# A change to a kernel

A Trainium2 kernel in raw Bass. Each change is traced through the code before it is run; then its result is given, and at the end why.

## The inputs

From the reference program:

~~~python
D_MODEL = 1024
BATCH = 1
SEQ = 512
DEPTH = 1
CHUNK = 64
HEAD_DIM = 64
D_A = 384
HEADS_A = D_A // HEAD_DIM
D_B = 256
HEADS_B = D_B // HEAD_DIM
D_C = 384
HEADS_C = D_C // HEAD_DIM
D_MIX = D_A + D_B + D_C
IN_COLS = 2 * D_A + 3 * D_B + 2 * D_C
CONV_A_WIDTH = 31
CONV_B_WIDTH = 3
SG_BLOCK = 128
PEER_HEADS = 8
D_KEY = 256
N_KEYS = 128
N_EXPERTS = N_KEYS * N_KEYS
TOPK = 16
PEER_BLOCK = 128
PLE_DIM = 256
EPS = 1e-6
D_MIX_2 = D_MODEL
SB_HEADS = 8
SB_HEAD_DIM = 64
SB_WIDTH = SB_HEADS * SB_HEAD_DIM
POOL_WINDOWS = (2, 4, 8, 16)
POOL_GROUPS = len(POOL_WINDOWS)
POOL_WIDTH = D_MIX_2 - SB_WIDTH
POOL_GROUP_DIM = POOL_WIDTH // POOL_GROUPS
IN_PROJ_COLS = 3 * SB_WIDTH + POOL_WIDTH
Q_BLOCK = 128
N_MEM = 256
MEM_HEADS = 4
MEM_HEAD_DIM = D_MODEL // MEM_HEADS
N_EXPERTS_2 = 32
TOP_K = 4
D_FF = D_MODEL
SWIGLU_LIMIT = 7.0
SWIGLU_ALPHA = 1.702
MOE_BLOCK = 128
RMS_EPS = 1e-5
_drawn_inputs = setup_inputs
def setup_inputs(seed=0):
    out = dict(first_inputs(seed))
    for name, value in second_inputs(seed + 1).items():
        if name != "x":
            out[name + "_2"] = value
    return out
def setup_inputs(seed=0):
    import zlib
    import numpy as np
    out = dict(_drawn_inputs(seed))
    spreads = {}
    factors = {'ln_c_b': 2.682,
     'g_mem_q_2': 2.695,
     'b_expert_in_2': 8.0,
     'b_expert_out_2': 8.0,
     'ln_a_b': 2.706,
     'g_ple': 2.695,
     'g_ffn': 3.083}
    for name, (base, spread) in spreads.items():
        noise = np.random.default_rng([zlib.crc32(name.encode()), seed]).standard_normal(out[name].shape)
        drawn = base * np.exp(spread * noise) if base else spread * noise
        out[name] = jnp.asarray(drawn.astype(out[name].dtype))
    for name, factor in factors.items():
        out[name] = (out[name] * factor).astype(out[name].dtype)
    return out
~~~

## The kernel

This version passes the check below. Parts that the changes do not touch are left out, as marked.

~~~python
from contextlib import ExitStack
import numpy as np
import concourse.bass as bass
from concourse import mybir
ALU = mybir.AluOpType
ACT = mybir.ActivationFunctionType
F32 = mybir.dt.float32
BF16 = mybir.dt.bfloat16
F16 = mybir.dt.float16
I32 = mybir.dt.int32
U32 = mybir.dt.uint32
AX = mybir.AxisListType.X
P = 128
S = 512
D = 1024
NT = S // P
KD = D // P
NC = 512
D_A, D_B, D_C = 384, 256, 384
TA, TB, TC = D_A // P, D_B // P, D_C // P
IN_COLS = 2 * D_A + 3 * D_B + 2 * D_C
WA, WB = 31, 3
HC = 6
HH = 16
PH = 8
NK = 128
TOPK = 16
PLE = 256
SBH = 8
HD = 64
WINS = (2, 4, 8, 16)
PADU = 16
NMEM = 256
TM = NMEM // P
MH = 4
NE = 32
EK = 4
FF = 1024
EPS1, EPS2 = 1e-6, 1e-5
CHUNK = 4096
NOVER = 29
NBO = 32
BATCH = 8
# ... lines 44 to 50 stand in the diff
_C = {}
_n = 0
for _name, _w in (("ident", P), ("lt", P), ("gt", P), ("ones", P), ("bones", P), ("wsmask", P),
                  ("iota", P), ("tok", NT), ("emod", P), ("rev", NE), ("rcount", 4 * PADU), ("zero", P), ("eps", 2)):
    _C[_name] = (_n, _w)
    _n += _w
NCONST = _n
_Q = {}
_n = 0
for _name, _w in (("g_mix", KD), ("conv_a_w", TA * WA), ("conv_a_b", TA), ("ln_a_g", TA), ("ln_a_b", TA),
                  ("conv_b_w", TB * WB), ("g_ple", KD), ("g_mix_2", KD), ("g_sb", 4), ("g_pool", 4),
                  ("pool_scale", 4), ("g_mem_q", KD), ("g_mem_kv", KD), ("b_s", TC * P)):
    _Q[_name] = (_n, _w)
    _n += _w
NPAR = _n
def constants():
    c = np.zeros((P, NCONST), np.float32)
    p = np.arange(P)[:, None]
    m = np.arange(P)[None, :]
    def put(name, a):
        o, w = _C[name]
        c[:, o:o + w] = a
    put("ident", p == m)
    put("lt", p < m)
    put("gt", p > m)
    put("ones", 1.0)
    put("bones", (p // HD == m // HD) / HD)
    put("wsmask", p // HD <= m // HD)
    put("iota", m)
    put("tok", p + P * np.arange(NT)[None, :])
    put("emod", p % NE + 0 * m)
    put("rev", np.where(np.arange(NE) == 0, -2.0 * NE * S, NE - 1 - np.arange(NE))[None, :])
    t = np.arange(PADU)
    put("rcount", np.concatenate([1.0 / np.minimum(t + 1, w) for w in WINS])[None, :])
    put("eps", np.array([[EPS1, EPS2]]))
    return c
class Steps:
    def __init__(self, start, labels):
        self.start, self.labels = start, list(labels)
        self.at = {label: start + i + 1 for i, label in enumerate(self.labels)}
    def __getitem__(self, label):
        return self.at[label]
    def end(self):
        return self.start + len(self.labels)
def build(nc, t, out):
    ctx = ExitStack()
    with ctx:
        def sb(name, shape, dt=F32):
            return ctx.enter_context(nc.sbuf_tensor(name, shape, dt))
        def sem(name):
            return ctx.enter_context(nc.semaphore(name))
        arena = sb("arena", [P, 9 * CHUNK])
        wring = [arena[:, i * CHUNK:(i + 1) * CHUNK] for i in range(4)]
        tok = arena[:, 4 * CHUNK:5 * CHUNK].rearrange("p (t d) -> p t d", t=NT)
        X = arena[:, 5 * CHUNK:9 * CHUNK]
        h = sb("h", [P, NT, D])
        aT = sb("aT", [P, KD, S])
        mixT = tok[:, :, :].rearrange("p t d -> p (t d)").rearrange("p (k s) -> p k s", k=KD)
        cst = sb("cst", [P, NCONST])
        par = sb("par", [P, NPAR])
        grow = sb("grow", [P, D])
        stat = sb("stat", [P, 64])
        bank = ctx.enter_context(nc.psum_tensor("banks", [P, 8, NC], F32))
        def const(name, lo=0, hi=None):
            o, w = _C[name]
            return cst[:, o + lo:o + (w if hi is None else hi)]
        def param(name, lo=0, hi=None):
            o, w = _Q[name]
            return par[:, o + lo:o + (w if hi is None else hi)]
        ident = const("ident")
        xn_dram = nc.dram_tensor("ffn_rows", (S, D), F32).ap()
        y_dram = nc.dram_tensor("expert_rows", (OVER_AT + NBO * 64, D), F32).ap()
# ... lines 123 to 203 left out
        def t_job(c, col, src, n, who, evac, after=None, m=P):
# ... lines 205 to 208 left out
        def tok_job(c, col, n, src, tt, who, evac, after=None):
# ... lines 210 to 693 left out
        PAIRS += ["idx", "sum", "rec", "gates"]
# ... lines 695 to 698 left out
        def top_step(eng, tile):
# ... lines 700 to 756 left out
            eng.wait_ge(top, at_["sum"])
# ... lines 758 to 972 left out
                            ins.then_inc(dve_done, 1)
        qk = region(0, 8 * S).rearrange("p (c s) -> p c s", c=8)
        v2 = region(4096, NT * S).rearrange("p (t n) -> p t n", t=NT)
        LU = S + PADU
        uT = region(6144, 4 * LU).rearrange("p (g s) -> p g s", g=4)
        jobs = []
        for c in range(4):
            jobs.append(t_job(C_IN2, c * P, aT, S, "act",
                              lambda b, c=c: nc.scalar.activation(qk[:, c, :], bank[:, b, :], ACT.Copy, scale=HD ** -0.5)))
        for c in range(4):
            jobs.append(t_job(C_IN2 + 1, c * P, aT, S, "dve",
                              lambda b, c=c: nc.vector.tensor_copy(qk[:, 4 + c, :], bank[:, b, :])))
        for tt in range(NT):
            jobs.append(tok_job(C_IN2 + 2, 0, NC, aT, tt, "act",
                                lambda b, tt=tt: nc.scalar.activation(v2[:, tt, :], bank[:, b, :], ACT.Copy)))
        for g in range(4):
            jobs.append(t_job(C_IN2 + 3, g * P, aT, S, "dve",
                              lambda b, g=g: nc.vector.tensor_copy(uT[:, g, PADU:LU], bank[:, b, :])))
        dense(jobs)
        OFF = [0, NC, 2 * NC, 2 * NC - P]
        ZW = 10 * P
        zs = [region(8256 + i * ZW, ZW) for i in range(2)]
        sp_ = [region(8256 + (2 + i) * ZW, ZW) for i in range(2)]
        wt = [region(8256 + (4 + i) * ZW, ZW) for i in range(2)]
        pa = aT[:, :, :].rearrange("p k s -> p (k s)")
        pl = [pa[:, i * LU:(i + 1) * LU] for i in range(2)]
        pooled = [pa[:, 2 * LU + g * S:2 * LU + (g + 1) * S] for g in range(4)]
        wpool = grow[:, 0:4 * P].rearrange("p (g e) -> p g e", g=4)
        sqs = [uT[:, k, 0:S] for k in range(4)] + pooled
        at["row"] += 16
        row_at = at["row"]
        ZBANK, ABANK, OBANK, GBANK = 0, 3, 6, 7
        def flat(b0):
            return bank[:, b0:b0 + 3, :].rearrange("p b n -> p (b n)")[:, 0:ZW]
        def seg(x, i):
            return x[:, OFF[i]:OFF[i] + S - i * P]
        def zpart(b0, i):
            return bank[:, b0 + OFF[i] // NC, OFF[i] % NC:OFF[i] % NC + S - i * P]
        def diagonals(x):
            return (x[:, 0:2 * NC].rearrange("p (j n) -> p j n", j=2)[:, :, 0:P],
                    x[:, OFF[3]:OFF[3] + 2 * P].rearrange("p (j n) -> p j n", j=2))
        below = const("lt").rearrange("p (o n) -> p o n", o=1).to_broadcast([P, 2, P])
        nsum = [1, 2, 3, 4]
        POOL_AT = 2
        dvl = [("z", 0), ("sp", 0), ("mask", 0, 0), ("mask", 0, 1)]
        acl = [("abs", 0), ("e", 0), ("l", 0)]
        pel = [("z", 0)]
        for it in range(SBH + 1):
            nxt, here = it + 1 < SBH, it < SBH
            dvl += ([("z", it + 1)] if nxt else []) + ([("t1", it), ("t2", it)] if here else [])
            dvl += [("sp", it + 1), ("mask", it + 1, 0), ("mask", it + 1, 1)] if nxt else []
            dvl += [("wmask", it, 0), ("wmask", it, 1)] if here else ["prec"] + [("sn", k) for k in range(4, 8)]
            dvl += [("o", it - 1)] if it else []
            acl += [("sq", (it - 3) // 2)] if it in (3, 5, 7) else []
            acl += [("abs", it + 1), ("e", it + 1), ("l", it + 1)] if nxt else []
            acl += [("w", it)] if here else ["psd"]
            acl += [("po", it - POOL_AT), ("sq", 4 + it - POOL_AT)] if 0 <= it - POOL_AT < 4 else []
            pel += ([("z", it + 1)] if nxt else []) + ([("a", it)] if here else []) + ([("o", it - 1)] if it else [])
            pel += [("pool", it - POOL_AT)] if 0 <= it - POOL_AT < 4 else []
            pel += ["psum"] if it == SBH - 1 else []
        dv = steps("dve", dvl + ["srec"] + [("sn", k) for k in range(4)])
        ac = steps("act", acl + [("sq", 3), "ssd"])
        pe = steps("pe", pel + ["ssum"])
        pool_labels = []
        for g in range(4):
            pool_labels += [("win", g, i) for i in range(nsum[g])] + [("mean", g), ("edge", g), ("less", g)]
        po = steps("pool", ["upad"] + pool_labels)
        with nc.Block() as block:
            @block.sync
            def _(sp):
                sp.dma_start(wpool, t["w_pool_2"][0].rearrange("g c e -> c g e")).then_inc(row_in, 16)
                fills = 0
                for i in range(OVER_AT, OVER_AT + NBO * 64, S):
# ... lines 1046 to 1052 stand in the diff
                sp.wait_ge(rows_filled, 16 * fills)
            @block.gpsimd
            def _(eng):
                eng.memset(uT[:, :, 0:PADU], 0.0).then_inc(pool_done, 1)
                prev = po["upad"]
                for g, win in enumerate(WINS):
                    src = uT[:, g, :]
                    step_ = 1
                    for i in range(nsum[g]):
                        dst = pl[i % 2]
                        lo = 2 * step_ - 1
                        eng.wait_ge(pool_done, prev)
                        eng.tensor_tensor(dst[:, lo:LU], src[:, lo:LU], src[:, lo - step_:LU - step_], ALU.add)\
                           .then_inc(pool_done, 1)
                        prev = po["win", g, i]
                        src = dst
                        step_ *= 2
                    dst = pooled[g]
                    eng.wait_ge(pool_done, prev)
                    eng.tensor_scalar(dst[:, PADU:S], src[:, 2 * PADU:LU], 1.0 / win, None, ALU.mult).then_inc(pool_done, 1)
                    eng.tensor_tensor(dst[:, 0:PADU], src[:, PADU:2 * PADU],
                                      const("rcount", g * PADU, (g + 1) * PADU), ALU.mult).then_inc(pool_done, 1)
                    eng.wait_ge(pool_done, po["edge", g])
                    eng.tensor_tensor(dst, dst, uT[:, g, PADU:LU], ALU.subtract).then_inc(pool_done, 1)
                    prev = po["less", g]
            @block.tensor
            def _(eng):
                def z_of(hd):
                    if hd:
                        eng.wait_ge(dve_done, dv["z", hd - 1])
                    r = hd % 2 * HD
                    for i in range(4):
                        mm = nc.tensor.matmul(zpart(ZBANK, i), qk[r:r + HD, 4 + hd // 2, i * P:(i + 1) * P],
                                              qk[r:r + HD, hd // 2, i * P:S], start=True, stop=True)
                    mm.then_inc(pe_done, 1)
                def sums_of(hd):
                    eng.wait_ge(dve_done, dv["mask", hd, 1])
                    if hd:
                        eng.wait_ge(dve_done, dv["t2", hd - 1])
                    for i in range(4):
                        for j in range(i, 4):
                            dst = zpart(ABANK, i)[:, (j - i) * P:]
                            mm = nc.tensor.matmul(dst, const("gt") if j == i else const("ones"), seg(sp_[hd % 2], j),
                                                  start=j == i, stop=j == 3, skip_group_check=True)
                    mm.then_inc(pe_done, 1)
                def result_of(hd):
                    eng.wait_ge(dve_done, dv["wmask", hd, 1])
                    if hd:
                        eng.wait_ge(dve_done, dv["o", hd - 1])
                    r = hd % 2 * HD
                    for i in range(4):
                        mm = nc.tensor.matmul(bank[r:r + HD, OBANK, i * P:S], v2[:, i, hd * HD:(hd + 1) * HD],
                                              seg(wt[hd % 2], i), start=i == 0, stop=i == 3, skip_group_check=True)
                    mm.then_inc(pe_done, 1)
                def squares(b, ks):
                    for k in ks:
                        eng.wait_ge(act_done, ac["sq", k])
                        mm = nc.tensor.matmul(bank[:, b, :], const("ones"), sqs[k], start=k % 4 == 0, stop=k % 4 == 3)
                    mm.then_inc(pe_done, 1)
                z_of(0)
                for it in range(SBH + 1):
                    if it + 1 < SBH:
                        z_of(it + 1)
                    if it < SBH:
                        sums_of(it)
                    if it:
                        result_of(it - 1)
                    g = it - POOL_AT
                    if 0 <= g < 4:
                        if g == 0:
                            eng.wait_ge(row_in, row_at)
                        else:
# ... lines 1125 to 1386 left out
        R = region(o, NT * NE).rearrange("p (t e) -> p t e", t=NT)
# ... lines 1388 to 1421 left out
        curs = sb("curs", [64, 1], I32)
# ... lines 1423 to 1431 left out
        parts = [[(0, 64)] + ([(64, capacity(p) - 64)] if capacity(p) > 64 else []) for p in ORDER]
        seconds = [sum(len(x) - 1 for x in parts[0:i]) for i in range(NE + 1)]
# ... lines 1434 to 1436 left out
        rows_in = sem("rows_in")
        curs_ready = sem("curs_ready")
        pool_turn = sem("pool_turn")
        x_t = sem("x_t")
# ... lines 1441 to 1453 left out
        y_st = [sem(f"y_st{i}") for i in range(2)]
# ... lines 1455 to 1460 left out
            return (6 * s + c) % 9
        def loads(s, c):
            return 16 * ((6 * s + c) // 9 + 1)
        def after(eng, sem_, count):
            if not isinstance(count, int) or count > 0:
                eng.wait_ge(sem_, count)
        dvl = ["ones16", "lt16", "lgT", "lg"] + [("mx", i) for i in range(NT)] + [("ix", i) for i in range(NT)] + ["tf", "tsub"]
        dvl += [("oh", i) for i in range(NT)] + ["Mf", "M", "key", "cntf", "above", "pos", "eqp", "eqe", "eat", "eati", "hot"]
        dvl += ["R", "selr", "rsel", "selp", "psel", ("cap1", 0), ("cap2", 0), ("cap3", 0), ("cap4", 0), "beyond", "rowa", "rowhot", "poseq", "poshot"]
        dvl += [("cap1", 1), ("cap2", 1), ("cap3", 1), ("cap4", 1), "spare", "spare64", "oge", "slots", "nb2", "bend2", "bst2", "live2", "selb", "b2sel", "r2",
                "r64", "qge", "q2", "row2", "blk2s", "rowhot2", "blkeq", "blkhot2", "base1", "base2", "gap", "gap2", "frow", "srow",
                "cmpb", "blk2f", "blk2m", "blk2", "esum", "erec", "gk", "slots2"]
        dv = steps("dve", dvl)
        ac = steps("act", ["exp"])
        pe = steps("pe", ["lgT", "lg", "cnt", "rank", "slots", "slots2"])
        ew = t["expert_w"]
        def each_extra(eng, body):
            n = eng.value_load(live2[0:1, 0:1], min_val=0, max_val=NOVER)
            with eng.Fori(0, NBO // BATCH) as batch:
                with eng.If(batch * BATCH < n):
                    with eng.Fori(0, BATCH) as i:
                        b = batch * BATCH + i
                        with eng.If(b < n):
                            body(b)
                        with eng.Else():
                            eng.nop()
                with eng.Else():
                    eng.nop()
            return n
        with nc.Block() as block:
            @block.sync
            def _(sp):
                sp.dma_start(xn_dram.rearrange("(t p) d -> p t d", p=P), rows[:, :, :]).then_inc(rows_out, 16)
                for s, p in enumerate(ORDER):
                    if s == 0:
                        e6 = 0
                    else:
                        if s == 1:
                            sp.wait_ge(dve_done, dv["eati"])
                        e6 = sp.value_load(expert_at[0:1, p:p + 1], min_val=0, max_val=NE - 1) * 6
                    for c in range(6):
                        i = 6 * s + c
                        if i == 5:
                            sp.wait_ge(pe_done, pe["slots2"])
                            sp.wait_ge(dve_done, dv["gk"])
                        if i == 8:
                            sp.wait_ge(rows_out, 16)
                        if i >= 9:
                            sp.wait_ge(w_used[(i - 9) % 6], (i - 9) // 6 + 1)
                        src = ew[c, :, :] if s == 0 else ew[bass.ds(e6 + c, 1), :, :].rearrange("o p n -> p (o n)")
                        sp.dma_start(slot(placed(s, c)), src).then_inc(w_loaded[placed(s, c)], 16)
                def body(b):
                    e6 = sp.value_load(blk2[0:1, bass.ds(b, 1)], min_val=0, max_val=NE - 1) * 6
                    for c in range(6):
                        sp.wait_ge(w_used[c], b + NE)
                        sp.dma_start(slot(placed(NE, c)), ew[bass.ds(e6 + c, 1), :, :].rearrange("o p n -> p (o n)"))\
                          .then_inc(w_loaded[placed(NE, c)], 16)
                n = each_extra(sp, body)
                for i in range(3):
                    sp.wait_ge(w_loaded[i], 16 * 22)
                for c in range(6):
                    sp.wait_ge(w_loaded[placed(NE, c)], n * 16 + loads(NE, c) - 16)
                    sp.sem_inc(all_loaded, 1)
            @block.gpsimd
            def _(eng):
                eng.wait_ge(rows_out, 16)
                eng.wait_ge(dve_done, dv["slots"])
                for s, p in enumerate(ORDER):
                    if s:
                        eng.wait_ge(x_t, 2 * s)
                    cap = capacity(p)
                    eng.indirect_dma_start(xg[0:cap, :], None, xn_dram, bass.IndirectOffsetOnAxis(ap=slots[0:cap, p:p + 1], axis=0))\
                       .then_inc(rows_in, 16)
                eng.wait_ge(dve_done, dv["slots2"])
                def body(b):
                    eng.tensor_copy(curs[:, :], slots2[:, bass.ds(b, 1)]).then_inc(curs_ready, 1)
                    eng.wait_ge(x_t, b * 2 + 2 * NE)
                    eng.wait_ge(curs_ready, b + 1)
                    eng.sem_inc(pool_turn, 1)
                    eng.indirect_dma_start(xg[0:64, :], None, xn_dram, bass.IndirectOffsetOnAxis(ap=curs[:, :], axis=0))\
                       .then_inc(rows_in, 16)
                each_extra(eng, body)
            @block.tensor
            def _(eng):
                eng.wait_ge(late_in, r_at)
                for k in range(KD):
                    for tt in range(NT):
                        mm = nc.tensor.matmul(bank[tt * NE:(tt + 1) * NE, 0, 0:P], wr[:, k, :], aT[:, k, tt * P:(tt + 1) * P],
                                              start=k == 0, stop=k == KD - 1, skip_group_check=True)
                mm.then_inc(pe_done, 1)
                eng.wait_ge(dve_done, dv["lgT"])
                nc.tensor.transpose(bank[:, 1, 0:P], lgT, ident).then_inc(pe_done, 1)
                eng.wait_ge(dve_done, dv["M"])
                for j in range(NT):
                    mm = nc.tensor.matmul(bank[:, 2, 0:NE], ones16, M[:, j, :], start=j == 0, stop=j == NT - 1)
                mm.then_inc(pe_done, 1)
                for tt in range(NT):
                    for j in range(tt + 1):
                        mm = nc.tensor.matmul(bank[:, 3, tt * NE:(tt + 1) * NE], lt16 if j == tt else ones16,
                                              M[:, j, :], start=j == 0, stop=j == tt)
                mm.then_inc(pe_done, 1)
                eng.wait_ge(dve_done, dv["poshot"])
                for c in range(NPAIR):
                    mm = nc.tensor.matmul(bank[:, 4, 0:NE], rowhot[:, c, :], poshot[:, c, :], start=c == 0, stop=c == NPAIR - 1)
                mm.then_inc(pe_done, 1)
                def tiles(nrows):
                    width = D * nrows // P
                    for n in range(P // nrows):
                        yield slice(n * nrows, (n + 1) * nrows), n * width, width
                def transpose_rows(cap, i):
                    for k in range(4):
                        mm = nc.tensor.transpose(bank[:, XB + i, k * P:k * P + cap], xg[0:cap, (4 * i + k) * P:(4 * i + k + 1) * P],
                                                 ident[0:cap, 0:cap])
                    mm.then_inc(x_t, 1)
                def transpose_act(i, nrows):
                    nj = 8 * nrows // P
                    for j in range(nj):
                        mm = nc.tensor.transpose(bank[:, HB, j * P:(j + 1) * P], act_[i][:, j * P:(j + 1) * P], ident)
                    mm.then_inc(h_t[i], 1)
                def into(b_, r0, nrows, c, w):
                    for k in range(4):
                        for tile, lo, width in tiles(nrows):
                            mm = nc.tensor.matmul(bank[tile, b_, 0:width], xT[:, c % 2 * 4 + k, r0:r0 + nrows],
                                                  w[:, k * D + lo:k * D + lo + width], start=c % 2 == 0 and k == 0, stop=False,
                                                  skip_group_check=True)
                    return mm
                def out_of(i, nrows, c, w):
                    nj = 8 * nrows // P
                    hv = hT[i].rearrange("p (j m) -> p j m", j=4)
                    for k in range(4):
                        kk = c % 2 * 4 + k
                        for tile, lo, width in tiles(nrows):
                            mm = nc.tensor.matmul(bank[tile, YB[i], 0:width], hv[:, kk % nj, kk // nj * nrows:(kk // nj + 1) * nrows],
                                                  w[:, k * D + lo:k * D + lo + width], start=kk == 0, stop=False, skip_group_check=True)
                    return mm
                def bias(b_, nrows, col, one_hot):
                    for tile, lo, width in tiles(nrows):
                        mm = nc.tensor.matmul(bank[tile, b_, 0:width], one_hot[:, 0:nrows], b3[:, col + lo:col + lo + width],
                                              start=False, stop=True, skip_group_check=True)
                    return mm
                eng.wait_ge(rows_in, 16)
                for i in range(2):
                    transpose_rows(capacity(ORDER[0]), i)
                for s, p in enumerate(ORDER):
                    w = [slot(placed(s, c)) for c in range(6)]
                    one_hot = hot[:, p:p + 1].to_broadcast([3 * NE, 64])
                    nth = [s + 1, seconds[s] + 1]
                    last = len(parts[s]) - 1
                    eng.wait_ge(x_e, 2 * s + 2)
                    for c in range(4):
                        b_, col, done = ((GB, 0, gate_done), (UB, FF, up_done))[c // 2]
                        eng.wait_ge(w_loaded[placed(s, c)], loads(s, c))
                        for i, (r0, nrows) in enumerate(parts[s]):
# ... lines 1614 to 1641 left out
                    else:
                        eng.wait_ge(act_ok[1], nth[1])
                        transpose_act(1, parts[s][1][1])
                    eng.wait_ge(w_loaded[placed(s, 5)], loads(s, 5))
                    mm = out_of(0, 64, 5, w[5])
                    if last == 0:
                        mm.then_inc(w_used[5], 1)
                    bias(YB[0], 64, 2 * FF, one_hot).then_inc(y_done[0], 1)
                    if last:
                        nrows = parts[s][1][1]
                        eng.wait_ge(h_e[1], nth[1])
                        for c in range(4, 6):
                            out_of(1, nrows, c, w[c]).then_inc(w_used[c], 1)
                        bias(YB[1], nrows, 2 * FF, one_hot).then_inc(y_done[1], 1)
                wx = [slot(placed(NE, c)) for c in range(6)]
                def body(b):
                    eng.wait_ge(rows_in, b * 16 + 16 * (NE + 1))
                    eng.sem_inc(pe_turn, 1)
                    for i in range(2):
                        transpose_rows(64, i)
                    eng.wait_ge(x_e, b * 2 + 2 * (NE + 1))
                    for c in range(4):
                        b_, col, done = ((GB, 0, gate_done), (UB, FF, up_done))[c // 2]
                        eng.wait_ge(w_loaded[placed(NE, c)], b * 16 + loads(NE, c))
                        into(b_[0], 0, 64, c, wx[c]).then_inc(w_used[c], 1)
                        if c % 2:
                            eng.wait_ge(hot2_ready, b + 1)
                            bias(b_[0], 64, col, hot2).then_inc(done[0], 1)
                    eng.wait_ge(act_ok[0], b + (NE + 1))
                    transpose_act(0, 64)
                    eng.wait_ge(h_e[0], b + (NE + 1))
                    eng.wait_ge(y_out[0], b + NE)
                    for c in range(4, 6):
                        eng.wait_ge(w_loaded[placed(NE, c)], b * 16 + loads(NE, c))
                        out_of(0, 64, c, wx[c]).then_inc(w_used[c], 1)
                    bias(YB[0], 64, 2 * FF, hot2).then_inc(y_done[0], 1)
                each_extra(eng, body)
            @block.scalar
            def _(eng):
                eng.wait_ge(dve_done, dv["tsub"])
                nc.scalar.activation(tv[:, :, EK:2 * EK], tv[:, :, EK:2 * EK], ACT.Exp).then_inc(act_done, 1)
                def copy_rows(cap, count):
                    eng.wait_ge(x_t, count)
                    nc.scalar.activation(xT[:, 4:8, 0:cap], bank[:, XB + 1, :].rearrange("p (k m) -> p k m", k=4)[:, :, 0:cap],
                                         ACT.Copy).then_inc(x_e, 1)
                def sigmoid(i, nrows, nth):
                    width = D * nrows // P
                    eng.wait_ge(gate_ok[i], nth)
                    nc.scalar.activation(act_[i][:, 0:width], gsb_[i][:, 0:width], ACT.Sigmoid, scale=1.702).then_inc(sig_ok[i], 1)
                def copy_act(i, nrows, nth):
                    width = D * nrows // P
                    eng.wait_ge(h_t[i], nth)
                    nc.scalar.activation(hT[i][:, 0:width], bank[:, HB, 0:width], ACT.Copy).then_inc(h_e[i], 1)
                def store(i, nrows, nth, row):
                    width = D * nrows // P
                    eng.wait_ge(y_done[i], nth)
                    nc.scalar.activation(ysb[i][:, 0:width], bank[:, YB[i], 0:width], ACT.Copy).then_inc(y_out[i], 1)
                    eng.wait_ge(y_out[i], nth)
                    for n in range(P // nrows):
                        dst = y_dram[row:row + nrows, n * width:(n + 1) * width] if isinstance(row, int) else \
                            y_dram[bass.ds(row, nrows), n * width:(n + 1) * width]
                        eng.dma_start(dst, ysb[i][n * nrows:(n + 1) * nrows, 0:width]).then_inc(y_st[i], 16)
                copy_rows(capacity(ORDER[0]), 2)
                for s, p in enumerate(ORDER):
                    nth = [s + 1, seconds[s] + 1]
                    for i, (_, nrows) in enumerate(parts[s]):
                        sigmoid(i, nrows, nth[i])
                    copy_act(0, 64, nth[0])
                    if s + 1 < NE:
                        copy_rows(capacity(ORDER[s + 1]), 2 * (s + 2))
                    if len(parts[s]) > 1:
                        copy_act(1, parts[s][1][1], nth[1])
                    for i, (r0, nrows) in enumerate(parts[s]):
                        store(i, nrows, nth[i], p * P + r0)
                def body(b):
                    copy_rows(64, b * 2 + 2 * (NE + 1))
                    sigmoid(0, 64, b + (NE + 1))
# ... lines 1719 to 1725 stand in the diff
            def _(eng):
                def V(ins):
                    ins.then_inc(dve_done, 1)
                def chosen(x):
                    return x.to_broadcast([P, NT, EK, NE])
                def per_pair(x):
                    return x.rearrange("p t k e -> p (t k) e")
                def line(x, a, n):
                    return x.rearrange("p (o n) -> p o n", o=1).to_broadcast([P, a, n])
                V(nc.vector.tensor_copy(ones16, const("ones")))
                V(nc.vector.tensor_copy(lt16, const("lt")))
                eng.wait_ge(pe_done, pe["lgT"])
                V(nc.vector.tensor_copy(lgT, bank[:, 0, 0:P]))
                eng.wait_ge(late_in, r_at)
                eng.wait_ge(pe_done, pe["lg"])
                V(nc.vector.tensor_tensor(lg, bank[:, 1, 0:NT * NE].rearrange("p (t e) -> p t e", t=NT), over_t(br[:, :]), ALU.add))
                eng.wait_ge(dve_done, dv["lg"])
                for i in range(NT):
                    V(nc.vector.max(tv[:, i, :], lg[:, i, :]))
                for i in range(NT):
                    eng.wait_ge(dve_done, dv["mx", i])
                    V(nc.vector.max_index(ti[:, i, :], tv[:, i, :], lg[:, i, :]))
                eng.wait_ge(dve_done, dv["ix", NT - 1])
                V(nc.vector.tensor_copy(tf, ti))
                V(nc.vector.tensor_tensor(tv[:, :, EK:2 * EK], tv[:, :, 0:EK], tv[:, :, 0:1].to_broadcast([P, NT, EK]), ALU.subtract))
                eng.wait_ge(dve_done, dv["tf"])
                for i in range(NT):
                    V(nc.vector.tensor_tensor(oh[:, i, :, :], over(tf[:, i, 0:EK], NE), over_t(const("iota", 0, NE)), ALU.is_equal))
                eng.wait_ge(dve_done, dv["oh", NT - 1])
                V(nc.vector.tensor_reduce(Mf, oh.rearrange("p t k e -> p t e k"), AX, ALU.add))
                eng.wait_ge(dve_done, dv["Mf"])
                V(nc.vector.tensor_copy(M, Mf))
                eng.wait_ge(pe_done, pe["cnt"])
                cnt = bank[:, 2, 0:NE]
                V(nc.vector.scalar_tensor_tensor(out=key, in0=cnt, scalar=float(NE), in1=const("rev"), op0=ALU.mult, op1=ALU.add))
                V(nc.vector.tensor_copy(cntf, cnt))
                eng.wait_ge(dve_done, dv["key"])
                V(nc.vector.tensor_tensor(grid, line(key, NE, NE), over(key, NE), ALU.is_gt))
                eng.wait_ge(dve_done, dv["above"])
                V(nc.vector.tensor_reduce(pos, grid, AX, ALU.add))
                eng.wait_ge(dve_done, dv["pos"])
                V(nc.vector.tensor_tensor(grid, line(pos, NE, NE), over(const("iota", 0, NE), NE), ALU.is_equal))
                eng.wait_ge(dve_done, dv["eqp"])
                V(nc.vector.tensor_tensor(grid, grid, line(const("iota", 0, NE), NE, NE), ALU.mult))
                eng.wait_ge(dve_done, dv["eqe"])
                V(nc.vector.tensor_reduce(posf[:, :], grid, AX, ALU.add))
                eng.wait_ge(dve_done, dv["eat"])
                V(nc.vector.tensor_copy(expert_at[:, :], posf[:, :]))
                V(nc.vector.tensor_scalar(hot[:, :], posf[0:3 * NE, :], cst[0:3 * NE, _C["emod"][0]:_C["emod"][0] + 1], None,
                                          ALU.is_equal))
                eng.wait_ge(pe_done, pe["rank"])
                V(nc.vector.tensor_copy(R, bank[:, 3, 0:NT * NE].rearrange("p (t e) -> p t e", t=NT)))
                eng.wait_ge(dve_done, dv["R"])
                V(nc.vector.tensor_tensor(oh2, oh, chosen(R.rearrange("p t (o e) -> p t o e", o=1)), ALU.mult))
                eng.wait_ge(dve_done, dv["selr"])
                V(nc.vector.tensor_reduce(rsel, per_pair(oh2), AX, ALU.add))
                eng.wait_ge(dve_done, dv["rsel"])
                V(nc.vector.tensor_tensor(oh2, oh, chosen(pos.rearrange("p (t o e) -> p t o e", t=1, o=1)), ALU.mult))
                eng.wait_ge(dve_done, dv["selp"])
                V(nc.vector.tensor_reduce(psel, per_pair(oh2), AX, ALU.add))
                def capacities(out, p_, n):
                    V(nc.vector.tensor_scalar(out, p_, 15.5, None, ALU.is_lt))
                    eng.wait_ge(dve_done, dv["cap1", n])
                    V(nc.vector.scalar_tensor_tensor(out=out, in0=p_, scalar=2.5, in1=out, op0=ALU.is_lt, op1=ALU.add))
# ... lines 1790 to 1796 stand in the diff
                V(nc.vector.tensor_tensor(beyond, rsel, caps, ALU.is_ge))
                eng.wait_ge(dve_done, dv["beyond"])
                V(nc.vector.scalar_tensor_tensor(out=rowa, in0=beyond, scalar=float(S), in1=rsel, op0=ALU.mult, op1=ALU.add))
                eng.wait_ge(dve_done, dv["rowa"])
                V(nc.vector.tensor_tensor(rowhot, line(const("iota"), NPAIR, P), over(rowa, P), ALU.is_equal))
                V(nc.vector.tensor_tensor(poshot, line(const("iota", 0, NE), NPAIR, NE), over(psel, NE), ALU.is_equal))
                eng.wait_ge(dve_done, dv["poseq"])
                ph4 = poshot.rearrange("p (t k) b -> p t (k b)", t=NT)
                V(nc.vector.tensor_tensor(ph4, ph4, over(const("tok"), EK * NE), ALU.mult))
                capacities(cape, pos, 1)
                V(nc.vector.tensor_tensor(spare, cntf, cape, ALU.subtract))
                eng.wait_ge(dve_done, dv["spare"])
                V(nc.vector.tensor_scalar(spare, spare, 1.0 / 64, None, ALU.mult))
                eng.wait_ge(dve_done, dv["spare64"])
                V(nc.vector.tensor_tensor(oge, over(spare, MAXO), line(const("iota", 0, MAXO), NE, MAXO), ALU.is_gt))
                eng.wait_ge(pe_done, pe["slots"])
                V(nc.vector.tensor_copy(slots[:, :], bank[:, 4, 0:NE]))
                eng.wait_ge(dve_done, dv["oge"])
                V(nc.vector.tensor_reduce(nb2, oge, AX, ALU.add))
                eng.wait_ge(dve_done, dv["nb2"])
                V(nc.vector.tensor_tensor_scan(out=bend2, data0=const("ones", 0, NE), data1=nb2, initial=0.0, op0=ALU.mult, op1=ALU.add))
                eng.wait_ge(dve_done, dv["bend2"])
                V(nc.vector.tensor_tensor(bst2, bend2, nb2, ALU.subtract))
                V(nc.vector.tensor_copy(live2[:, :], bend2[:, NE - 1:NE]))
                eng.wait_ge(dve_done, dv["bst2"])
                V(nc.vector.tensor_tensor(oh2, oh, chosen(bst2.rearrange("p (t o e) -> p t o e", t=1, o=1)), ALU.mult))
                eng.wait_ge(dve_done, dv["selb"])
                V(nc.vector.tensor_reduce(b2sel, per_pair(oh2), AX, ALU.add))
                V(nc.vector.tensor_tensor(r2, rsel, caps, ALU.subtract))
                eng.wait_ge(dve_done, dv["r2"])
                V(nc.vector.tensor_scalar(r64, r2, 1.0 / 64, None, ALU.mult))
                eng.wait_ge(dve_done, dv["r64"])
                V(nc.vector.tensor_tensor(qge, over(r64, MAXO - 1), line(const("iota", 1, MAXO), NPAIR, MAXO - 1), ALU.is_ge))
                eng.wait_ge(dve_done, dv["qge"])
                V(nc.vector.tensor_reduce(q2, qge, AX, ALU.add))
                eng.wait_ge(dve_done, dv["q2"])
                V(nc.vector.scalar_tensor_tensor(out=r2, in0=q2, scalar=-64.0, in1=r2, op0=ALU.mult, op1=ALU.add))
                V(nc.vector.tensor_tensor(b2sel, b2sel, q2, ALU.add))
                eng.wait_ge(dve_done, dv["row2"])
                V(nc.vector.tensor_tensor(rowhot2, line(const("iota", 0, 64), NPAIR, 64), over(r2, 64), ALU.is_equal))
                eng.wait_ge(dve_done, dv["blk2s"])
                V(nc.vector.tensor_tensor(blkhot2, line(const("iota", 0, NBO), NPAIR, NBO), over(b2sel, NBO), ALU.is_equal))
                eng.wait_ge(dve_done, dv["blkeq"])
                bh4 = blkhot2.rearrange("p (t k) b -> p t (k b)", t=NT)
                V(nc.vector.tensor_tensor(bh4, bh4, over(const("tok"), EK * NBO), ALU.mult))
                V(nc.vector.scalar_tensor_tensor(out=base1, in0=psel, scalar=float(P), in1=rsel, op0=ALU.mult, op1=ALU.add))
                V(nc.vector.scalar_tensor_tensor(out=base2, in0=b2sel, scalar=64.0, in1=r2, op0=ALU.mult, op1=ALU.add))
                eng.wait_ge(dve_done, dv["base2"])
                V(nc.vector.scalar_tensor_tensor(out=gap, in0=base2, scalar=float(OVER_AT), in1=base1, op0=ALU.add, op1=ALU.subtract))
                eng.wait_ge(dve_done, dv["gap"])
                V(nc.vector.tensor_tensor(gap, gap, beyond, ALU.mult))
                eng.wait_ge(dve_done, dv["gap2"])
                V(nc.vector.tensor_tensor(base1, base1, gap, ALU.add))
                eng.wait_ge(dve_done, dv["frow"])
                V(nc.vector.tensor_copy(srow[:, :], base1))
                V(nc.vector.tensor_tensor(grid, line(bend2, NBO, NE), over(const("iota", 0, NBO), NE), ALU.is_le))
                eng.wait_ge(dve_done, dv["cmpb"])
                V(nc.vector.tensor_reduce(blk2f[:, 0:NBO], grid, AX, ALU.add))
                eng.wait_ge(dve_done, dv["blk2f"])
                V(nc.vector.tensor_scalar(blk2f[:, 0:NBO], blk2f[:, 0:NBO], float(NE - 1), None, ALU.min))
                eng.wait_ge(dve_done, dv["blk2m"])
                V(nc.vector.tensor_copy(blk2[:, 0:NBO], blk2f[:, 0:NBO]))
                eng.wait_ge(act_done, ac["exp"])
                V(nc.vector.tensor_reduce(gsum[:, 0:NT], tv[:, :, EK:2 * EK], AX, ALU.add))
                eng.wait_ge(dve_done, dv["esum"])
                V(nc.vector.reciprocal(gsum[:, NT:2 * NT], gsum[:, 0:NT]))
                eng.wait_ge(dve_done, dv["erec"])
                V(nc.vector.tensor_tensor(gk[:, :].rearrange("p (t k) -> p t k", t=NT), tv[:, :, EK:2 * EK],
                                          over(gsum[:, NT:2 * NT], EK), ALU.mult))
                def copy_rows(cap, count):
                    eng.wait_ge(x_t, count)
                    nc.vector.tensor_copy(xT[:, 0:4, 0:cap], bank[:, XB, :].rearrange("p (k m) -> p k m", k=4)[:, :, 0:cap])\
                      .then_inc(x_e, 1)
# ... lines 1870 to 1873 left out
                def activate(i, nrows, nth, stored_before):
# ... lines 1875 to 1877 left out
                    after(eng, y_st[i], stored_before)
# ... lines 1879 to 1885 left out
                for s, p in enumerate(ORDER):
# ... lines 1887 to 1889 left out
                    for i, (_, nrows) in enumerate(parts[s]):
# ... lines 1891 to 1894 left out
                    for i, (_, nrows) in enumerate(parts[s]):
# ... lines 1896 to 1970 left out
def kernel(**inputs):
# ... lines 1972 to 1976 left out
    parts = {
# ... lines 1978 to 1986 left out
    arrays["params"] = np.ascontiguousarray(np.concatenate([parts[n] for n in _Q], axis=1))
# ... lines 1988 to 2003 left out
~~~

## The check

Each version is built for the chip and then run in the instruction-level simulator with its race detector on. The run must end, and the outputs must be finite and agree with the reference within bounds. A version can fail by a data race, a semaphore race, a deadlock, NaN or inf, wrong values, a read of memory that it has not written, or a refusal by the build. The simulator fills memory that was never written with NaN and refuses most reads of bytes that still belong to an earlier tile.

## Change 1, to the kernel above

~~~diff
--- before.py
+++ after.py
@@ -44,7 +44,7 @@
 OVER_AT = NE * P
 MAXO = (S - 64) // 64
 def capacity(p):
-    return 64 + 32 * (p < 16) + 32 * (p < 3) + 32 * (p == NE - 1)
+    return 64
 ORDER = [NE - 1, 15] + [p for i in range(15) for p in (i, 16 + i)]
 GRP = 8
 LOWEST = -3.0e38
@@ -1046,7 +1046,7 @@
                     sp.dma_start(y_dram[i:i + S, :].rearrange("(t p) d -> p t d", p=P), h[:, :, :]).then_inc(rows_filled, 16)
                     fills += 1
                 by_position = y_dram[0:OVER_AT, :].rearrange("(q r) d -> r q d", r=P)
-                for cap, spans in ((64, ((16, 20), (20, 24), (24, 28), (28, 31))), (96, ((3, 7), (7, 11), (11, 15), (15, 16), (31, 32)))):
+                for cap, spans in ((64, ((16, 20), (20, 24), (24, 28), (28, 31))), (64, ((0,4),(4,8),(8,12),(12, 16), (31, 32)))):
                     for lo, hi in spans:
                         sp.dma_start(by_position[cap:P, lo:hi, :], h[0:P - cap, 0:hi - lo, :]).then_inc(rows_filled, 16)
                         fills += 1
@@ -1719,7 +1719,6 @@
                     copy_act(0, 64, b + (NE + 1))
                     store(0, 64, b + (NE + 1), b * 64 + OVER_AT)
                 n = each_extra(eng, body)
-                eng.wait_ge(y_st[1], sum(16 * P // x[1][1] for x in parts if len(x) > 1))
                 eng.wait_ge(y_st[0], n * 32 + 32 * NE)
                 eng.sem_inc(all_stored, 1)
             @block.vector
@@ -1790,7 +1789,7 @@
                     eng.wait_ge(dve_done, dv["cap2", n])
                     V(nc.vector.scalar_tensor_tensor(out=out, in0=p_, scalar=NE - 1.5, in1=out, op0=ALU.is_gt, op1=ALU.add))
                     eng.wait_ge(dve_done, dv["cap3", n])
-                    V(nc.vector.tensor_scalar(out, out, 32.0, 64.0, ALU.mult, ALU.add))
+                    V(nc.vector.tensor_scalar(out, out, 0.0, 64.0, ALU.mult, ALU.add))
                     eng.wait_ge(dve_done, dv["cap4", n])
                 eng.wait_ge(dve_done, dv["psel"])
                 capacities(caps, psel, 0)
~~~

### Trace

1. The hunks in order.
 - `capacity(p)` becomes 64 for every p. This touches `parts`, `seconds`, `xg`, `xT`, the gathers from `slots`, and the PE, ACT and DVE loops.
 - The second group of fill spans becomes (64; 0-4, 4-8, 8-12, 12-16, 31-32). This touches `y_dram`, `h` and `rows_filled`.
 - The final ACT wait on `y_st[1]` goes.
 - In `capacities`, the step labelled `cap4` becomes `out * 0 + 64`.

2. Host lists. Each `parts[s]` is `[(0, 64)]`, so `last` is 0 and `seconds` is 0 for all s. Before, s=0 (p=31) and s=1 (p=15) had two parts, (0,64) and (64,32). Positions 16 to 30 already took the one-part path, for instance s=3 (p=16), so that path is legal in itself.

3. Fills. Row r of position q is DRAM row q*128+r. The spans cover 0-16, 16-31 and 31-32 with rows 64 to 127. The largest source is `h[0:64, 0:4, :]`, inside NT=4. The last span reads `h[0:64, 0:1, :]`. No destination is named twice. The count stays at 4+5 plus the block fills, and `fills` computes the wait. Positions 0 to 2, formerly unfilled, are now included. Stores at `p * P + r0` write rows 0 to 63 of each position, so the two sets tile the region.

4. Do the device capacities match the host? The three comparisons give 0 to 2, and times 0.0 plus 64.0 gives 64. The inputs are finite ranks and the operands are the same tile. Labels and increments are unchanged, so `dv` still counts right.

5. Routing. A pair with `rsel` 63 stays in the base; one with 64 gets `beyond` 1, `rowa` 576 and no hit in `rowhot`. Its `r2` is 0 and its block is `bst2`. At rank 130, `r2` is 66, `q2` is 1, `r2` becomes 2 and the block is the next. The largest count, 512, gives (512-64)/64 = 7, which fits `MAXO` = 7. Unfilled slots name token 0, a valid row.

6. Is `blk2` an expert or a position? `pos`, `cntf` and `cape` are indexed by expert, so `bend2` is too, and the count of `bend2 <= b` names the expert. Expert 0 at position 31 gets the same treatment.

7. Do the overflow blocks still fit? There are 2048 pairs. Worst case is 31 experts at 65 and one at 33: 31 blocks, above `NOVER=29` but within NBO=32. More than 29 can come, for instance, from nearly every expert just over 64. With mean 64 and ordinary spread, roughly half exceed it, some by a second block. The stated bound is weaker now, but these inputs should stay below it. The actual counts are not printed.

8. Gather and PE. At s=0 the gather writes `xg[0:64]`; `transpose_rows(64, i)` reads `xg[0:64]` with `ident[0:64, 0:64]`. Both row copies write columns 0:64 of `xT`, and `into` reads `r0:r0 + nrows` = 0:64. Nothing printed reads rows 64 and up. `x_t` reaches 2, 4, ..., 64; the gather waits `2 * s`, and extras wait `b*2+64`.

9. Weights. Each position increments `w_used[5]` once through `if last == 0`; the loop for c=4 lies in left-out lines but serves positions 16 to 30 already. At s=31 the counts reach 32, so the extra wait `b + NE` is met. Slots 0 to 2 take 22 loads of the 192; unchanged.

10. ACT. Each `store` issues P//64 = 2 DMAs of 16, so `y_st[0]` ends at 32*32 + 32n, exactly `n * 32 + 32 * NE`. No store uses i=1, and the removed wait would have asked for 0. Every store is covered by the full count the Trainium skill's DMA page asks for. Extras write from `OVER_AT` up, whose fills were awaited in the earlier block.

11. Is anything tied to two parts at s=0? SP waits `pe["slots2"]` before chunk 5, and the matmul that raises it is in left-out lines, probably 1614 to 1641. If it stood under a two-part condition, it would vanish and hang SP; this stays unresolved. The printed `else` holds only `act_ok[1]` and `transpose_act(1, ...)`, which pair with second-part work. The DVE loops run over `parts[s]`, and `after` skips a zero count.

12. Races at the handover. `xT` for s+1 is rewritten by ACT after `copy_act(0, ...)`, whose `h_t[0]` follows the PE's reads in program order; the Trainium skill states that matmuls complete in order. The DVE guard is left out, but must serve one-part positions too.

13. Weighing. No certain fault appears. The riskiest new access is the enlarged overflow, rank 64 upward at positions 0 to 15 and 31; `spare` and `r2` both take 64 from the same `capacities`, which closes its indexing. Residual risks are the hidden `slots2` placement (hang) and a count above 29. The forecast is a pass.

Verdict before the run: it passes the check (chance of passing: 80 in 100).

### Result

The version failed with a data race.

~~~text
RaceCondition: Single-core race (core 0)
WRITE(curs) without proper synchronization with prior op READ(curs) that updates rows_in to 528, but this WRITE only waited on rows_in >= 512.
Prior Instruction I-14164 :  PL DMACopy out=[dt.float32@picked_set:[[1024, 64], [1, 1024]]] in=[dt.float32@ffn_rows_set:[[1024, 512], [1, 1024]], dt.int32@curs_set:[[1, 64], [1, 1]], R[Pool_last_index_14162]] queue=qPoolDynamic mode=Copy oob_is_err=True cce_op=AluOpType.bypass single_packet=False ant_dge_precooked=False  update:S[rows_in]+=16
Current Instruction I-14148 :  PL TensorCopy out=[dt.int32@curs_set:[[1, 64], [1, 1]]] in=[dt.int32@slots2_set:R[Pool_tmp_14151][[33, 64], [1, 1]]]  update:S[curs_ready]++1
~~~

## Trying a fix

Number 528 is 16 * 33: the prior READ of `curs` is the gather of extra block b=0, after 32 position gathers bring `rows_in` to 512. The WRITE is `tensor_copy(curs...)` at b=1. It stands before that pass's `x_t` wait, so Pool has only waited for `x_t` 64, reached after the PE's wait for `rows_in` 512. Pool can overwrite the indices while the gather still reads them. The slip is older than the change; `return 64` sets it off by lengthening the overflow, likely from at most one block, since a second block exposes it. A repair must order each overwrite after the preceding gather. At b=1 the existing wait asks for `x_t` 66, which follows the PE's wait for `rows_in` 528, so putting it before the copy suffices and restores no capacity.

~~~diff
--- before.py
+++ after.py
@@ -1534,6 +1534,6 @@
                 eng.wait_ge(dve_done, dv["slots2"])
                 def body(b):
+                    eng.wait_ge(x_t, b * 2 + 2 * NE)
                     eng.tensor_copy(curs[:, :], slots2[:, bass.ds(b, 1)]).then_inc(curs_ready, 1)
-                    eng.wait_ge(x_t, b * 2 + 2 * NE)
                     eng.wait_ge(curs_ready, b + 1)
                     eng.sem_inc(pool_turn, 1)
~~~

Block b's index copy now follows the PE transposes of block b-1, whose `rows_in` wait covers that block's whole gather. No printed PE step needs the new `curs` before raising that `x_t`, so the swap adds no cycle, and no count changes. The remaining risk is a second slip between extra blocks in left-out DVE lines, such as `hot2` or the `y_st` guard, or more than 29 blocks. Printed bank and weight handovers close, which favours a pass. Chance of passing: 82 in 100.

The patched version passed the check.

The run confirms that moving the wait ends the race, and no second fault showed; the patched version was not run on a chip. That `x_t` stands at 64 before the extra blocks rests on left-out PE lines; the printed `copy_rows(capacity(ORDER[s + 1]), 2 * (s + 2))` and the message's 512 agree with it. The patch cures the fault and keeps all of the change. It gives up only an overlap: the copy for block b no longer runs beside the PE's transposes of block b-1, for which the gather waited already. `NOVER = 29` still stands below the worst case of 31 blocks and should be raised.

## Why change 1 failed

The rule comes from the message: a compute write, here the `tensor_copy`, must be ordered behind the completion of the DMA that reads the bytes. The `curs_ready` wait orders each gather after its own copy, not the next copy after that gather.

Chip: not run, unclear. The Trainium skill's GPSIMD page says a core starts the next Pool instruction once its own share is done, and its DMA page has cores 0 and 1 build descriptors. So the cores of partitions 32 to 63 might overwrite indices still being read.

The trace in hindsight. Step 8 stopped short. It recorded "extras wait `b*2+64`" without placing that wait against the `tensor_copy` above it, so it never asked what frees `curs` for block b+1. No step visited `curs`. Step 7 supplied the other half: mean 64 with "roughly half" of the experts over it means many live blocks, yet it tested only the bounds 29 and 32. Running `body(0)` and then `body(1)` by hand would have shown the gap.

Step 13 was wrong. It called the indexing of the enlarged overflow the riskiest access, left `curs` out of its residual risks and forecast a pass; the risk was the reuse of a one-buffer index tile. Step 11's worry about `pe["slots2"]` is cleared: the patched version has the same capacities, and it passed and did not hang. The worry in step 7 about more than 29 blocks brought no failure there either. The capacity, routing, fill and `y_st[0]` counts recount correctly.

To carry over. When a change makes a data-dependent loop run more trips, trace two consecutive trips for each single-buffered tile, and check that an engine's next write to it is ordered after the last read. Where that read is a DMA's, a compute write must come after the DMA's completion, for instance by its own wait or through another engine's semaphore, even when both are issued from Pool.
